# A change to a kernel

A Trainium2 kernel in raw Bass. Each change is traced through the code before it is run; then its result is given, and at the end why.

## The inputs

From the reference program:

~~~python
D_MODEL = 1024
BATCH = 1
SEQ = 256
DEPTH = 2
GRID_W = 64
CTX_LEN = 256
LN_EPS = 1e-5
D_CONV = 512
CONV_WIDTH = 31
N_Q_HEADS = 8
N_KV_HEADS = 2
HEAD_DIM = 64
WINDOW = 128
BLOCK = 128
ROPE_BASE = 10000.0
D_ATTN = N_Q_HEADS * HEAD_DIM
D_KV = N_KV_HEADS * HEAD_DIM
N_MLSTM_HEADS = 4
MLSTM_HEAD_DIM = 128
D_MLSTM = N_MLSTM_HEADS * MLSTM_HEAD_DIM
CHUNK = 64
N_GATE_COLS = 2 * 2 * N_MLSTM_HEADS
N_BRANCHES = 3
IN_SPLITS = (2 * D_CONV, D_ATTN, D_KV, D_KV, D_MLSTM, D_MLSTM, D_MLSTM, D_MLSTM, N_GATE_COLS, N_BRANCHES * D_MODEL)
D_IN = 2 * D_CONV + D_ATTN + 2 * D_KV + 4 * D_MLSTM + N_GATE_COLS + N_BRANCHES * D_MODEL
N_EXPERTS = 16
N_GROUPS = 4
EXPERTS_PER_GROUP = N_EXPERTS // N_GROUPS
TOP_K = 2
D_EXPERT = 512
kernel_name = "hybrid_conv_swa_mlstm_moe_dit"
_drawn_inputs = setup_inputs
def setup_inputs(seed: int = 0) -> dict:
    key = jax.random.key(seed)
    ks = iter(jax.random.split(key, 40))
    f32 = jnp.float32
    def nrm(shape, scale):
        return jax.random.normal(next(ks), shape, f32) * scale
    D = D_MODEL
    beta = (8.0 * DEPTH) ** -0.25
    f_bias = jnp.linspace(3.0, 6.0, N_MLSTM_HEADS, dtype=f32)
    ig_b = nrm((DEPTH, 2, N_MLSTM_HEADS), 0.1)
    fg_b = f_bias + nrm((DEPTH, 2, N_MLSTM_HEADS), 0.1)
    return {
        "x": nrm((BATCH, SEQ, D), 1.0),
        "c": nrm((BATCH, D), 1.0),
        "ctx": nrm((BATCH, CTX_LEN, D), 1.0),
        "c_ctx": nrm((D,), 1.0),
        "ln_in_g": 1.0 + nrm((D,), 0.02),
        "ln_in_b": nrm((D,), 0.02),
        "w_router": nrm((D, N_EXPERTS), D ** -0.5),
        "b_router": nrm((N_EXPERTS,), 0.01),
        "w_mod": nrm((DEPTH, D, 6 * D), D ** -0.5),
        "b_mod": nrm((DEPTH, 6 * D), 0.02),
        "w_in": nrm((DEPTH, D, D_IN), D ** -0.5),
        "conv_w": nrm((DEPTH, CONV_WIDTH, D_CONV), CONV_WIDTH ** -0.5),
        "conv_b": nrm((DEPTH, D_CONV), 0.02),
        "conv_ln_g": 1.0 + nrm((DEPTH, D_CONV), 0.02),
        "conv_ln_b": nrm((DEPTH, D_CONV), 0.02),
        "w_a_out": nrm((DEPTH, D_CONV, D), D_CONV ** -0.5),
        "attn_sink": nrm((DEPTH, N_Q_HEADS), 0.5),
        "w_b_out": nrm((DEPTH, D_ATTN, D), D_ATTN ** -0.5),
        "mlstm_gate_b": jnp.stack([ig_b, fg_b], axis=2),
        "mlstm_norm_g": 1.0 + nrm((DEPTH, D_MLSTM), 0.02),
        "w_c_out": nrm((DEPTH, D_MLSTM, D), D_MLSTM ** -0.5),
        "w_out": nrm((DEPTH, D, D), beta * D ** -0.5),
        "ln1_g": 1.0 + nrm((DEPTH, D), 0.02),
        "ln1_b": nrm((DEPTH, D), 0.02),
        "moe_w_gu": nrm((DEPTH, N_EXPERTS, D, 2 * D_EXPERT), D ** -0.5),
        "moe_w_dn": nrm((DEPTH, N_EXPERTS, D_EXPERT, D), beta * D_EXPERT ** -0.5),
        "ln2_g": 1.0 + nrm((DEPTH, D), 0.02),
        "ln2_b": nrm((DEPTH, D), 0.02),
    }
def setup_inputs(seed=0):
    import zlib
    import numpy as np
    out = dict(_drawn_inputs(seed))
    spreads = {}
    factors = {'conv_b': 6.042,
     'conv_ln_g': 7.382,
     'conv_ln_b': 8.0,
     'attn_sink': 22.82,
     'mlstm_norm_g': 7.351}
    for name, (base, spread) in spreads.items():
        noise = np.random.default_rng([zlib.crc32(name.encode()), seed]).standard_normal(out[name].shape)
        drawn = base * np.exp(spread * noise) if base else spread * noise
        out[name] = __import__('jax').numpy.asarray(drawn.astype(out[name].dtype))
    for name, factor in factors.items():
        out[name] = (out[name] * factor).astype(out[name].dtype)
    return out
~~~

## The kernel

This version passes the check below. Parts that the changes do not touch are left out, as marked.

~~~python
from contextlib import ExitStack
import numpy as np
import concourse.bass as bass
from concourse import mybir
F32 = mybir.dt.float32
ALU = mybir.AluOpType
ACT = mybir.ActivationFunctionType
AX_X = mybir.AxisListType.X
P = 128
D = 1024
KD = D // P
DEPTH = 2
S_LAT, S_CTX = 256, 256
T = S_LAT + S_CTX
TT = T // P
D_CONV, TAPS = 512, 31
PAD = TAPS // 2
CT = D_CONV // P
NQ, NKV, DH = 8, 2, 64
NH, MH = 4, 128
WINDOW, GRID_W, ROPE_BASE = 128, 64, 10000.0
NE, NG, EPG, DE, TOP_K = 16, 4, 4, 512, 2
FT = DE // P
EPS = 1e-5
ALPHA = (2.0 * DEPTH) ** 0.25
A_SCALE = DH ** -0.5
K_SCALE = MH ** -0.5
NEG = -1e30
NS = 6
SLOT = KD * 256
BANKS = 8
ROTATED = 7
MOD_BANK = 7
CAP = P // 2
NX = KD + FT
MAX_BLOCKS = 32
NO_ROW = float(8 * T)
C_A, C_Q, C_K, C_V = 0, 1024, 1536, 1664
C_MQ, C_MK, C_MV, C_MO, C_MG, C_BG = 1792, 2304, 2816, 3328, 3840, 3856
SH1, SC1, G1, SH2, SC2, G2 = 0, 8, 16, 24, 32, 40
N_MOD = 6 * KD
UNITS = [(h, d) for h in range(NH) for d in range(2)]
def token_tiles(layer):
    return TT if layer < DEPTH - 1 else S_LAT // P
def attention_units(layer):
    return [(qt, h) for qt in range(token_tiles(layer)) for h in range(NQ)]
def key_range(qt):
    return (0, T) if qt < S_LAT // P else (S_LAT, T)
MOD_GROUPS = [
    [(0, u) for u in range(4)],
    [(0, u) for u in range(4, 12)],
    [(1, u) for u in (0, 1, 2, 3, 6, 7, 8, 9, 11)],
    [(1, u) for u in (4, 5, 10)],
]
MOD_HALVES = [[(m, u, half) for m, u in group for half in range(2)] for group in MOD_GROUPS]
MOD_ORDER = [x for halves in MOD_HALVES for x in halves]
MOD_AT = 2 * max(len(group) for group in MOD_GROUPS) - 2
PREP_STEP = 4
TOKENS_STEP = 6
def mod_group(m, u):
    return next(g for g, group in enumerate(MOD_GROUPS) if (m, u) in group)
# ... lines 62 to 65 left out
MOD_SPOTS = ([("mqk", t) for t in range(8)] + [("mv", c, h) for c in range(2) for h in range(2)]
# ... lines 67 to 72 left out
def scan_ranges(s, d, n):
# ... lines 74 to 76 left out
    elif s == 1:
        full = [] if d == 0 else [(0, P)]
    elif s == 2:
# ... lines 80 to 83 left out
def scan_tiles(t, d):
    return [s for s in range(TT) if s == t or any(a <= t * P < b for a, b in scan_ranges(s, d, T))]
# ... lines 86 to 93 left out
def blocks(layer):
    tokens = token_tiles(layer) * P
    return (TOP_K * tokens - NE) // CAP + NE
# ... lines 97 to 105 left out
def psum_order():
    order = [("c",), ("prep",)]
    order += [("tr1", 0, 0, k) for k in range(KD // 2)]
    order += [("tr1", 0, 1, k) for k in range(2)] + [("modt", 0)]
    for l in range(DEPTH):
# ... lines 111 to 117 left out
        order += [("mqk", l, t) for t in range(8)]
# ... lines 119 to 138 left out
        order += [("bga", l, 0), ("bgb", l, 0), ("bgc", l, 0)]
        order += [("yc", l, h) for h in range(NH)]
        for j in range(KD):
            order += [(b, l, j) for b in ("bga", "bgb", "bgc")] if j else []
            order += [(b, l, j) for b in ("ya", "yb", "yc_")]
        order += [("g1", l, c) for c in range(nt)]
        order += [("out", l, c, h) for h in range(nt // 2) for c in range(4)]
        for h in range(nt // 2):
            order += [("tr2", l, h, k) for k in range(KD // 2)]
            order += [("router", l, h)]
            order += [("scores", l)] if h == nt // 2 - 1 else []
            order += [("nat", l, t, c) for t in (2 * h, 2 * h + 1) for c in range(2)]
        order += [("g2", l, c) for c in range(nt)]
        order += [("count", l)]
        order += [("table", l)]
        order += [("modt", 3)] if l == 0 else []
    return order, {key: (n % ROTATED, n // ROTATED) for n, key in enumerate(order)}
def route_constants():
    p = np.arange(P)[:, None]
    blocks_from = np.broadcast_to(CAP * np.arange(MAX_BLOCKS + 1)[None, :], (P, MAX_BLOCKS + 1))
    place_in_block = np.broadcast_to(np.arange(P)[None, :] % CAP, (P, P))
    token = p + P * np.arange(TT)[None, :]
    rows = [np.stack([token + 1, 2 * token + c + 1, 0 * token], 2).reshape(P, 3 * TT) for c in range(2)]
    return np.concatenate([blocks_from, place_in_block, *rows, p // CAP - 2], 1).astype(np.float32)
def host_constants():
    nf = DH // 4
    inv = ROPE_BASE ** (-np.arange(nf, dtype=np.float32) / np.float32(nf))
    pos = np.arange(S_LAT)
    row, col = pos // GRID_W, pos % GRID_W
    d = np.arange(P) % DH
    ang = np.where((d < DH // 2)[:, None], row[None, :], col[None, :]).astype(np.float32) * inv[d % nf][:, None]
    second = (d % (2 * nf)) >= nf
    cos, sin = np.cos(ang), np.where(second[:, None], np.sin(ang), -np.sin(ang))
    partner = np.arange(P) + np.where(second, -nf, nf)
    perm = np.zeros((P, P), np.float32)
    perm[partner, np.arange(P)] = 1.0
    q = np.arange(S_LAT).reshape(2, P, 1)
    k = np.arange(T).reshape(1, 1, T)
    band = np.where((np.abs(q - k) <= WINDOW) | (k >= S_LAT), 0.0, NEG).astype(np.float32).transpose(1, 0, 2)
    s, t = np.arange(P)[:, None], np.arange(P)[None, :]
    tri = np.stack([np.where(s <= t, 0.0, NEG), np.where(s >= t, 0.0, NEG)], 1).astype(np.float32)
    return {
        "k_ident": np.eye(P, dtype=np.float32),
        "k_perm": perm,
        "k_select": (np.arange(P)[:, None] % 32 == np.arange(32)[None, :]).astype(np.float32),
        "k_before": ((s < t) / np.float32(D_CONV)).astype(np.float32),
        "k_blocks": np.concatenate([np.arange(32), CAP * np.arange(1, 9)]).astype(np.float32),
        "k_route": route_constants(),
        "k_rope": np.stack([cos, sin], 1).astype(np.float32),
        "k_band": np.ascontiguousarray(band),
        "k_tri": np.ascontiguousarray(tri),
    }
def build(nc, a, out):
    order, place = psum_order()
    with ExitStack() as ctx:
        def sb(name, shape):
            return ctx.enter_context(nc.sbuf_tensor(name, shape, F32))
        H = sb("H", [P, TT, D])
        uT = sb("uT", [P, KD, T])
        ring = sb("ring", [P, NS, SLOT])
        arena = sb("arena", [P, KD, T])
        upad = sb("upad", [P, CT, 2, S_LAT + 2 * PAD])
        convT = sb("convT", [P, CT, T])
        qkT = sb("qkT", [P, 6, T])
        v_tok = sb("v_tok", [P, TT, NKV * DH])
        mqk = sb("mqk", [P, 8, T])
        mv_tok = sb("mv_tok", [P, TT, NH, MH + 1])
        mo_tok = sb("mo_tok", [P, TT, NH, MH])
        yab = sb("yab", [P, 8, T])
# ... lines 208 to 211 left out
        before = sb("before", [P, P])
        block_row = sb("block_row", [P, 40])
        rope = sb("rope", [P, 2, S_LAT])
        band = sb("band", [P, 2, T])
# ... lines 216 to 228 left out
        negM_tok = sb("negM_tok", [64, T])
        gate_cols = sb("gate_cols", [P, 8, 64])
        eps = sb("eps", [P, 1])
        ones_row = sb("ones_row", [64, T])
# ... lines 233 to 240 left out
        den = sb("den", [P, 3, 2])
        hstat = sb("hstat", [P, 4, TT * NH])
        r_sc = sb("r_sc", [P, TT, NE])
        r_sel = sb("r_sel", [P, TT, NE])
        r_rank = sb("r_rank", [P, TT, NE])
        r_cmp = gate_cols[:, 2, :].rearrange("p (t e) -> p t e", t=TT)
        r_hi = gate_cols[:, 3, :].rearrange("p (t g e) -> p t g e", t=TT, g=NG)
        r_gs = sb("r_gs", [P, TT, NG])
        r_grank = sb("r_grank", [P, TT, NG])
        r_gcmp = sb("r_gcmp", [P, TT, NG])
        r_sum = sb("r_sum", [P, TT])
        gates = sb("gates", [P, TT, NE])
        r_cnt = sb("r_cnt", [P, (TT + 1) * NE])
        r_blk = sb("r_blk", [P, 5, NE])
        r_over = gate_cols[:, 0:2, :].rearrange("p a (x b) -> p (a x) b", b=8)
        r_slot = sb("r_slot", [P, 2, TT])
        r_expert = sb("r_expert", [1, 32])
        x_row = ctx.enter_context(nc.sbuf_tensor("x_row", [P, MAX_BLOCKS // 2], mybir.dt.uint32))
        y_row = ctx.enter_context(nc.sbuf_tensor("y_row", [P, MAX_BLOCKS], mybir.dt.uint32))
        expert_id = ctx.enter_context(nc.sbuf_tensor("expert_id", [1, 32], mybir.dt.int32))
        blocks_to = ctx.enter_context(nc.sbuf_tensor("blocks_to", [1, NE], mybir.dt.int32))
        n_blocks = [blocks(l) for l in range(DEPTH)]
        n_pairs = [block_pairs(l) for l in range(DEPTH)]
        us = nc.dram_tensor("us", [T, D], F32).ap()
        ys = nc.dram_tensor("ys", [T * TOP_K * 2, 512], F32).ap()
        cw_rows = arena[0:TAPS, 0:DEPTH, :]
        small_rows = arena[0:N_MOD + 12, 2, 0:DEPTH * P].rearrange("r (l c) -> r l c", l=DEPTH)
        c_rows = arena[0:16, 3, 0:P]
        norm_rows = arena[0:32 * DEPTH, 4, 0:P]
        flat = arena[:, :, :].rearrange("p a b -> p (a b)")
        sq = flat[:, 0:CT * T].rearrange("p (a b) -> p a b", a=CT)
        grow = arena
        s_buf = arena
        w_buf = arena
        merged = arena
        u_nat = flat.rearrange("p (a b) -> p a b", a=TT)
        y_tok = [buf.rearrange("p a b -> p (a b)")[:, u * 2 * D:(u + 1) * 2 * D] for buf in (arena[:, :, :], yab[:, :, :])
                 for u in range(2)]
        routing = mqk[:, :, :].rearrange("p a b -> p (a b)")
        in_place = routing[:, 0:2 * TT * P].rearrange("p (c t r) -> p c t r", c=2, t=TT)
        o = 2 * TT * P
        told = routing[:, o:o + 2 * TT * 3 * MAX_BLOCKS].rearrange("p (c t s b) -> p c t s b", c=2, t=TT, s=3)
        o += 2 * TT * 3 * MAX_BLOCKS
        from_block = routing[:, o:o + 2 * TT * (MAX_BLOCKS + 1)].rearrange("p (c t b) -> p c t b", c=2, t=TT)
        o += 2 * TT * (MAX_BLOCKS + 1)
        in_block = routing[:, o:o + 2 * TT * MAX_BLOCKS].rearrange("p (c t b) -> p c t b", c=2, t=TT)
        o += 2 * TT * MAX_BLOCKS
        r_pick = routing[:, o:o + 2 * TT * NE].rearrange("p (c t e) -> p c t e", c=2, t=TT)
        o += 2 * TT * NE
        r_blocks = routing[:, o:o + 2 * TT].rearrange("p (c t) -> p c t", c=2)
        o += 2 * TT
        r_place = routing[:, o:o + 2 * TT].rearrange("p (c t) -> p c t", c=2)
        o += 2 * TT
        table = routing[:, o:o + 3 * MAX_BLOCKS]
        o += 3 * MAX_BLOCKS
        no_row = routing[:, o:o + MAX_BLOCKS]
        o += MAX_BLOCKS
        x_row_f, y_row_f = routing[:, o:o + MAX_BLOCKS], routing[:, o + MAX_BLOCKS:o + 2 * MAX_BLOCKS]
        assert o + 2 * MAX_BLOCKS <= 7 * T
        w_slot = table[:, 2 * MAX_BLOCKS:3 * MAX_BLOCKS]
        route_row = mqk[:, 7, 0:MAX_BLOCKS + 1 + P + 6 * TT + 1]
        o = MAX_BLOCKS + 1
        block_from, place_row = route_row[:, 0:o], route_row[:, o:o + P]
        o += P
        r_told = route_row[:, o:o + 6 * TT].rearrange("p (c t s) -> p c t s", c=2, s=3)
        half_row = route_row[:, o + 6 * TT:o + 6 * TT + 1]
        x_blk = convT[:, :, :].rearrange("p a b -> p (a b)").rearrange("p (u d) -> p u d", u=2)
        xT_blk = mo_tok[:, :, :, :].rearrange("p a b c -> p (a b c)").rearrange("p (u k t) -> p u k t", u=2, k=KD)
        y_blk = qkT[:, 0:2, :]
        silu_blk = qkT[:, 2, :].rearrange("p (u c) -> p u c", u=2)
        hid_blk = qkT[:, 3, :].rearrange("p (u c) -> p u c", u=2)
        hT_blk = v_tok[:, :, :].rearrange("p a b -> p (a b)").rearrange("p (u c) -> p u c", u=2)
        ln_rows = mo_tok[:, :, :, :].rearrange("p a b c -> p (a b c)")
        ln_g, ln_b = ln_rows[:, 0:D], ln_rows[:, D:2 * D]
        g_rows = [qkT[:, 4:6, :].rearrange("p a b -> p (a b)"),
                  upad[:, :, :, :].rearrange("p a b c -> p (a b c)")[:, 0:D]]
        tri_buf = upad[:, :, :, :].rearrange("p a b c -> p (a b c)")[:, 0:2 * TT * P]\
            .rearrange("p (u s t) -> p u s t", u=2, s=TT)
        r_cover = negM_tok[0:1, 0:32 * NE].rearrange("p (b e) -> p b e", b=32)
        mod_rows = upad[:, :, :, :].rearrange("p a b c -> p (a b c)")[:, 2 * TT * P:2 * TT * P + 512]
        router_rows = upad[:, :, :, :].rearrange("p a b c -> p (a b c)")[:, 2 * TT * P:2 * TT * P + T]
        hacc = convT[:, :, :].rearrange("p t (h d) -> p t h d", h=NH)
        hsq = arena[:, 0:TT, :].rearrange("p t (h d) -> p t h d", h=NH)
        yc = qkT
        sig = mqk
        psum = [ctx.enter_context(nc.psum_tensor(f"psum{b}", [P, 512], F32)) for b in range(BANKS)]
        def sem(name):
            return ctx.enter_context(nc.semaphore(name))
        ready = [sem(f"psum_ready{b}") for b in range(ROTATED)]
        drained = [sem(f"psum_drained{b}") for b in range(ROTATED)]
        mod_used, mod_kept = sem("modulation_half_used"), sem("modulation_rows_kept")
        loaded = [sem(f"slot_loaded{s}") for s in range(NS)]
# ... lines 333 to 339 left out
        wgate_loaded = sem("wgate_loaded")
        wgate_cleared = sem("wgate_cleared")
        consts_set = sem("consts_set")
        c_ready = sem("c_ready")
        h_ready = sem("h_ready")
        ln_var, ln_std = sem("ln_var"), sem("ln_std")
        conv_ready, sq_ready, scaled_ready, ya_ready = (sem("conv_ready"), sem("conv_squares"), sem("conv_scaled"),
                                                        sem("ya_ready"))
        rope_ready = sem("rope_ready")
        yb_done = sem("attention_done")
        gate_x, gate_l, gate_m, gate_em = sem("gate_negabs"), sem("gate_softplus"), sem("gate_m"), sem("gate_exp_m")
        s_ready, p_exp, p_ready = sem("scores_ready"), sem("probs_exp"), sem("probs_ready")
        tri_ready = sem("tri_ready")
        hc_ready, hsq_ready, hvar, hstd, hn_ready = (sem("head_centered"), sem("head_squares"), sem("head_var"),
                                                     sem("head_std"), sem("head_normed"))
        merged_ready = sem("merged_ready")
        out_gates_ready = sem("output_gates_ready")
        G_BANK, D_BANK, H_BANK, X_BANK = (0, 1), (2, 3), (4, 5), (6, 7)
        pairs_ready = [sem(f"pair_transposes_ready{i}") for i in range(2)]
        pairs_drained = [sem(f"pair_transposes_drained{i}") for i in range(2)]
        up_drained = sem("block_up_drained")
        silu_ready = sem("block_silu_ready")
        hidT_ready, hidT_drained = sem("block_hidden_transposed"), sem("block_hidden_drained")
        down_drained = sem("block_down_drained")
        w_loaded = [sem(f"expert_part_loaded{x}") for x in range(NX)]
        w_used = [sem(f"expert_part_used{x}") for x in range(NX)]
        up_ready, down_ready = w_used[KD - 1], w_used[NX - 1]
        pair_loaded = [sem(f"pair_tokens_loaded{u}") for u in range(2)]
        us_stored = [sem(f"token_rows_stored{t}") for t in range(TT)]
        route_row_loaded, routed = sem("routing_constants_loaded"), sem("slot_rows_ready")
        y_stored = [sem(f"block_output_stored{u}") for u in range(2)]
        picked, counted, told_ready = sem("choices_ready"), sem("slots_ready"), sem("slots_told")
        gathered = [sem(f"outputs_gathered{t}") for t in range(TT)]
        dve_chain, act_chain, out_sent = sem("dve_chain"), sem("act_chain"), sem("out_sent")
        def bank(*key):
            return psum[place[key][0]]
        def wait_ready(eng, *key):
            eng.wait_ge(ready[place[key][0]], place[key][1] + 1)
        def wait_bank(pe, *key):
            if place[key][1] > 0:
                pe.wait_ge(drained[place[key][0]], place[key][1])
        def wait_drained(eng, *key):
            eng.wait_ge(drained[place[key][0]], place[key][1] + 1)
        def ready_of(*key):
            return ready[place[key][0]]
        def drained_of(*key):
            return drained[place[key][0]]
        blk_base = [sum(n_blocks[:l]) for l in range(DEPTH)]
        pair_base = [sum(n_pairs[:l]) for l in range(DEPTH)]
# ... lines 389 to 397 left out
        def slot8(s):
            return ring[:, s, :].rearrange("p (k n) -> p k n", k=KD)
        def slot4(s):
            return ring[:, s, :].rearrange("p (k n) -> p k n", k=FT)
        def slot_wide(s):
            return ring[:, s, :].rearrange("p (k n) -> p k n", k=4)
        stream = []
        for l in range(DEPTH):
# ... lines 406 to 408 left out
            def used_modulation(x):
                if x:
                    stream.append((("mod",) + x, mod_used, MOD_ORDER.index(x) + 1))
# ... lines 412 to 419 left out
            for c in range(4):
                used(("mqk", l, c), ("mqk", l, 2 * c + 1))
                for g in range(2):
                    used_modulation(mod_at(l, "mqk", 2 * c + g))
# ... lines 424 to 446 left out
            for x in range(NS):
                stream.append((("expert", l, x), w_used[2 * x + 1], blk_base[l] + n_blocks[l]))
        index = {key: n for n, (key, _, _) in enumerate(stream)}
        def slot_of(*key):
            return index[key] % NS
        def wait_slot(eng, *key):
            n = index[key]
            layers_before = sum(index[("expert", l, 0)] < n for l in range(DEPTH))
            eng.wait_ge(loaded[n % NS], 32 * (n // NS + 1 - layers_before))
# ... lines 456 to 491 left out
        def _(sp):
            def load(key):
                s = index[key] % NS
# ... lines 495 to 502 left out
                elif kind == "a":
# ... lines 504 to 506 left out
                elif kind == "v":
                    pairs = [(w8[:, 4 * g:4 * g + 4, 0:P], win[l][:, 4 * g:4 * g + 4, C_V:C_V + P]) for g in range(2)]
                elif kind == "kk":
# ... lines 510 to 512 left out
                    for dst, src in copies[2:4]:
                        sp.dma_start(dst, src).then_inc(k_copy_loaded, 16)
                elif kind in ("q", "mqk", "mv", "mo"):
                    c0 = {"q": C_Q, "mqk": C_MQ, "mv": C_MV, "mo": C_MO}[kind] + 256 * key[2]
                    pairs = [(w8[:, 4 * g:4 * g + 4, :], win[l][:, 4 * g:4 * g + 4, c0:c0 + 256]) for g in range(2)]
                elif kind in ("bga", "bgb", "bgc"):
                    c0 = C_BG + "abc".index(kind[2]) * D + 256 * key[2]
                    pairs = [(w8[:, 4 * g:4 * g + 4, :], win[l][:, 4 * g:4 * g + 4, c0:c0 + 256]) for g in range(2)]
                elif kind == "yab":
                    c = slice(256 * key[2], 256 * key[2] + 256)
                    pairs = [(w8[:, 4 * g:4 * g + 4, :], wbr[l][g][:, :, c]) for g in range(2)]
                elif kind == "yc":
                    c = slice(256 * key[2], 256 * key[2] + 256)
                    pairs = [(w8[:, 2 * g:2 * g + 2, :], wbr[l][2][:, 2 * g:2 * g + 2, c]) for g in range(2)]
                elif kind == "out":
                    c = slice(256 * key[2], 256 * key[2] + 256)
                    pairs = [(w8[:, 4 * g:4 * g + 4, :], wout[l][:, 4 * g:4 * g + 4, c]) for g in range(2)]
                for dst, src in pairs:
                    sp.dma_start(dst, src).then_inc(loaded[s], 16)
            def load_when_free(key):
                n = index[key]
                if n >= NS:
                    sp.wait_ge(stream[n - NS][1], stream[n - NS][2])
                load(key)
            def load_expert(l):
                gu = a["moe_w_gu"][l].rearrange("e (p k) n -> k e p n", k=KD)
                dn = a["moe_w_dn"][l].rearrange("e (q p k) n -> q k e p n", q=2, k=2)
                parts = [gu[x] for x in range(KD)] + [dn[x // 2, x % 2] for x in range(FT)]
                for e in range(NE):
                    if e == 1:
                        sp.wait_ge(counted, l + 1)
                    if e:
                        before_e = sp.value_load(blocks_to[0:1, e - 1:e], min_val=1, max_val=n_blocks[l])
                    for x in range(NX):
                        n = index[("expert", l, x // 2)]
                        if e:
                            sp.wait_ge(w_used[x], before_e + blk_base[l])
                        elif x % 2 == 0:
                            sp.wait_ge(stream[n - NS][1], stream[n - NS][2])
                        sp.dma_start(ring[:, n % NS, (x % 2) * D:(x % 2 + 1) * D], parts[x][e])\
                            .then_inc(w_loaded[x], 16)
            for dst, src in first_small:
                sp.dma_start(dst, src).then_inc(c_rows_loaded, 16)
            keys = [key for key, _, _ in stream]
            at = 0
            while at < len(keys):
                key = keys[at]
                l = key[1]
                if key[0] == "expert":
                    load_expert(l)
                    at += NS
                else:
                    load_when_free(key)
                    at += 1
            sp.wait_ge(h_ready, sum(NORM_TILES))
            sp.dma_start(out.rearrange("b (t p) d -> p (b t) d", p=P), H[:, 0:2, :]).then_inc(out_sent, 16)
            sp.wait_ge(out_sent, 16)
            for u in range(2):
                sp.wait_ge(pair_loaded[u], 16 * pairs_before(DEPTH, u))
            for x in range(NX):
                sp.wait_ge(w_loaded[x], 16 * NE * DEPTH)
        @block.gpsimd
        def _(pool):
            def load_norm_rows(w):
                pool.wait_ge(rows_used, w)
                for x, dst in (("g", ln_g), ("b", ln_b)):
                    pool.dma_start(dst, a[f"ln{2 - w % 2}_{x}"][(w - 1) // 2].partition_broadcast(P))\
                        .then_inc(ln_loaded, 16)
            def dispatch_and_collect(l):
                nt, nb, npair = token_tiles(l), n_blocks[l], n_pairs[l]
                if l:
                    for u in range(2):
                        pool.wait_ge(pair_loaded[u], 16 * pairs_before(l, u))
                for t in range(nt):
                    for h in range(2):
                        wait_drained(pool, "nat", l, t, h)
                    pool.dma_start(us[t * P:(t + 1) * P, :], u_nat[:, t, :]).then_inc(us_stored[t], 16)
                def gather_pair(p):
                    if p >= 2:
                        pool.wait_ge(pairs_ready[1], pair_base[l] + p - 1)
                    pool.indirect_dma_start(x_blk[:, p % 2, :], None, us, bass.IndirectOffsetOnAxis(x_row[:, p:p + 1], 0),
                                            bounds_check=T - 1, oob_is_err=False)\
                        .then_inc(pair_loaded[p % 2], 16)
                pool.wait_ge(routed, 2 * l + 1)
                for t in range(nt):
                    pool.wait_ge(us_stored[t], 16 * (l + 1))
                gather_pair(0)
                gather_pair(1)
                pool.wait_ge(routed, 2 * l + 2)
                if l:
                    for t in range(TT):
                        pool.wait_ge(gathered[t], 16)
                for b in range(nb):
                    if b % 2 == 0 and b // 2 + 2 < npair:
                        gather_pair(b // 2 + 2)
                    pool.wait_ge(down_drained, blk_base[l] + b + 1)
                    pool.indirect_dma_start(ys, bass.IndirectOffsetOnAxis(y_row[:, b:b + 1], 0), y_blk[:, b % 2, :], None,
                                            bounds_check=2 * TOP_K * T - 1, oob_is_err=False)\
                        .then_inc(y_stored[b % 2], 16)
                pool.wait_ge(up_ready, blk_base[l] + nb)
                load_norm_rows(2 * l + 2)
            for tile, (name, n) in enumerate((("x", S_LAT // P), ("ctx", S_CTX // P))):
                pool.dma_start(H[:, 2 * tile:2 * tile + 2, :],
                               a[name].rearrange("b (t p) d -> p (b t) d", p=P)).then_inc(x_loaded[tile], 16)
            wait_ready(pool, "gate", 0, 0)
            pool.dma_start(ln_g, a["ln_in_g"].partition_broadcast(P)).then_inc(ln_loaded, 16)
            pool.dma_start(ln_b, a["ln_in_b"].partition_broadcast(P)).then_inc(ln_loaded, 16)
            pool.wait_ge(consts_set, 1)
            for dst, src in setup:
                pool.dma_start(dst, src).then_inc(setup_loaded, 16)
            for l in range(DEPTH):
                if l:
                    wait_ready(pool, "ig", l - 1)
                else:
                    pool.wait_ge(wgate_cleared, 1)
                for typ in range(2):
                    for d in range(2):
                        c = C_MG + 8 * d + 4 * typ
                        r = 64 * typ + 32 * d
                        pool.dma_start(wgate[:, :, r:r + NH], win[l][:, :, c:c + NH]).then_inc(wgate_loaded, 16)
                pool.wait_ge(hn_ready, l + 1)
                load_norm_rows(2 * l + 1)
                pool.dma_start(route_row, a["k_route"]).then_inc(route_row_loaded, 16)
# ... lines 636 to 644 left out
        def _(pe):
# ... lines 646 to 665 left out
            for l in range(DEPTH):
                nt = token_tiles(l)
                n = nt * P
                def modulation(x):
# ... lines 670 to 673 left out
                    s = MOD_GROUPS[g].index((m, u))
# ... lines 675 to 737 left out
                by_channel(wgate, 0, T, "ig", l)
                wait_slot(pe, "kk", l)
                pe.wait_ge(k_copy_loaded, 32 * (l + 1))
                for g in range(NKV):
                    by_channel(slot8(slot_of("kk", l)), g * P, T, "qk", l, 4 + g)
# ... lines 743 to 750 left out
                for c in range(4):
                    wait_slot(pe, "mqk", l, c)
                    for g in range(2):
                        by_channel(slot8(slot_of("mqk", l, c)), g * P, n if c < 2 else T, "mqk", l, 2 * c + g)
                        modulation(mod_at(l, "mqk", 2 * c + g))
                def by_token(kind, c, tiles):
                    wait_slot(pe, kind, l, c)
                    w = slot8(slot_of(kind, l, c))
                    for h in range(tiles // 2):
# ... lines 760 to 767 left out
                        elif c == 0:
# ... lines 769 to 834 left out
                for t in range(8):
                    wait_drained(pe, "mqk", l, t)
# ... lines 837 to 839 left out
                for i in range(len(UNITS) + 2):
# ... lines 841 to 860 left out
                    if 0 <= i - 1 < len(UNITS):
                        h, d = UNITS[i - 1]
                        for s in range(TT):
                            wait_bank(pe, "st", l, i - 1, s)
                            done(mm(bank("st", l, i - 1, s)[:, 0:n], mqk[:, NH + h, s * P:(s + 1) * P],
                                    mqk[:, h, 0:n]), "st", l, i - 1, s)
# ... lines 867 to 964 left out
                wait_bank(pe, "table", l)
                for c in range(2):
                    for t in range(nt):
                        last = mm(bank("table", l)[:, 0:3 * MAX_BLOCKS], in_place[:, c, t, :],
                                  told[:, c, t, :, :].rearrange("p s b -> p (s b)"), (c, t) == (0, 0), (c, t) == (1, nt - 1))
                done(last, "table", l)
                if l == 0:
                    modulation_columns(3)
                uses = {}
                final = ("modt", 3) if l == 0 else ("table", l)
                for key in order[:order.index(final) + 1]:
                    uses[place[key][0]] = place[key][1] + 1
                for bk, use in uses.items():
                    pe.wait_ge(drained[bk], use)
                nb, npair = n_blocks[l], n_pairs[l]
                base, pbase = blk_base[l], pair_base[l]
                def pair_transposes(p):
                    u = p % 2
                    pe.wait_ge(pair_loaded[u], 16 * (pairs_before(l, u) + p // 2 + 1))
                    for i in range(2):
                        if pbase + p:
                            pe.wait_ge(pairs_drained[i], pbase + p)
                        for k in range(4):
                            last = nc.tensor.transpose(psum[X_BANK[i]][:, k * P:(k + 1) * P],
                                                       x_blk[:, u, (4 * i + k) * P:(4 * i + k + 1) * P], ident[:, :])
                        last.then_inc(pairs_ready[i], 1)
                def part(x):
                    return ring[:, index[("expert", l, x // 2)] % NS, (x % 2) * D:(x % 2 + 1) * D]
                def up(b, x, loads):
                    bank_ = psum[G_BANK[b % 2]]
                    for k in (2 * x, 2 * x + 1):
                        pe.wait_ge(w_loaded[k], loads)
                        w = part(k).rearrange("p (g n) -> p g n", g=2)
                        for q in range(2):
                            last = mm(bank_[q * CAP:(q + 1) * CAP, :],
                                      xT_blk[:, (b // 2) % 2, k, (b % 2) * CAP:(b % 2 + 1) * CAP],
                                      w[:, :, q * 256:(q + 1) * 256], k == 0, k == KD - 1)
                        last.then_inc(w_used[k], 1)
                def hidden_transposes(b):
                    pe.wait_ge(up_drained, base + b + 1)
                    if base + b >= 2:
                        pe.wait_ge(hidT_drained, base + b - 1)
                    for i in range(2):
                        last = nc.tensor.transpose(psum[H_BANK[b % 2]][:, i * P:(i + 1) * P],
                                                   hid_blk[:, b % 2, i * P:(i + 1) * P], ident[:, :])
                    last.then_inc(hidT_ready, 1)
                def down(b, loads):
                    pe.wait_ge(hidT_drained, base + b + 1)
                    if base + b >= 2:
                        pe.wait_ge(down_drained, base + b - 1)
                    for x in range(FT):
                        q, k = divmod(x, 2)
                        pe.wait_ge(w_loaded[KD + x], loads)
                        for half in range(2):
                            last = mm(psum[D_BANK[b % 2]][half * CAP:(half + 1) * CAP, :],
                                      hT_blk[:, b % 2, k * P + q * CAP:k * P + (q + 1) * CAP],
                                      part(KD + x)[:, half * 512:(half + 1) * 512], x == 0, x == FT - 1)
                        last.then_inc(w_used[KD + x], 1)
                pair_transposes(0)
                pe.wait_ge(counted, l + 1)
                loads = None
                for b in range(nb):
                    loads_before, e = loads, pe.value_load(expert_id[0:1, b:b + 1], min_val=0, max_val=NE - 1)
                    loads = e * 16 + 16 * (NE * l + 1)
                    if b % 2 == 0:
                        for i in range(2):
                            pe.wait_ge(pairs_drained[i], pbase + b // 2 + 1)
                    if base + b >= 2:
                        pe.wait_ge(up_drained, base + b - 1)
                    up(b, 0, loads)
                    if b:
                        hidden_transposes(b - 1)
                    up(b, 1, loads)
                    if b:
                        down(b - 1, loads_before)
                    up(b, 2, loads)
                    if b % 2 == 0 and b // 2 + 1 < npair:
                        pair_transposes(b // 2 + 1)
                    up(b, 3, loads)
                hidden_transposes(nb - 1)
                down(nb - 1, loads)
                pe.wait_ge(down_drained, base + nb)
        @block.scalar
        def _(act):
            chain = [0]
            def link(ins):
                chain[0] += 1
                ins.then_inc(act_chain, 1)
                act.wait_ge(act_chain, chain[0])
# ... lines 1054 to 1063 left out
            for l in range(DEPTH):
# ... lines 1065 to 1105 left out
                for t in (4, 5, 0, 1, 2, 3):
                    w = T if t >= 4 else n
# ... lines 1108 to 1113 left out
                for t in range(8):
                    w = n if t < 4 else T
                    wait_ready(act, "mqk", l, t)
                    f(mqk[:, t, 0:w], bank("mqk", l, t)[:, 0:w], ACT.Copy,
                      scale=1.0 if t < 4 else K_SCALE).then_inc(drained_of("mqk", l, t), 1)
# ... lines 1119 to 1240 left out
                base, pbase = blk_base[l], pair_base[l]
# ... lines 1242 to 1252 left out
                def output(b):
# ... lines 1254 to 1257 left out
                    f(y_blk[:, u, :], psum[D_BANK[u]][:, :], ACT.Copy, scale=w_slot[:, b:b + 1]).then_inc(down_drained, 1)
# ... lines 1259 to 1271 left out
                for t in range(nt):
                    act.dma_start(y_tok[t], ys[4 * P * t:4 * P * (t + 1), :].rearrange("(p r) d -> p (r d)", p=P))\
# ... lines 1274 to 1276 left out
        def _(dve):
            v = nc.vector
            chain = [0]
            def link(ins):
                chain[0] += 1
                ins.then_inc(dve_chain, 1)
                dve.wait_ge(dve_chain, chain[0])
# ... lines 1284 to 1346 left out
            for l in range(DEPTH):
# ... lines 1348 to 1422 left out
                def reorder(dst, src, back):
                    lat, ctx_ = (slice(0, S_LAT), slice(S_LAT, T))
                    rev_lat, rev_ctx = slice(S_LAT - 1, None, -1), slice(T - 1, S_LAT - 1, -1)
# ... lines 1426 to 1471 left out
                            ins = v.scalar_tensor_tensor(s_buf[:, b, :], bank("S", l, i)[:, :], A_SCALE, band[:, qt, :],
                                                         ALU.mult, ALU.add)
                        else:
                            ins = v.tensor_scalar(s_buf[:, b, k0:k1], bank("S", l, i)[:, k0:k1], A_SCALE, None, ALU.mult)
# ... lines 1476 to 1612 left out
                for e in range(4):
                    v.memset(r_grank[:, :, e:e + 1], float(3 - e))
                    last = v.memset(r_rank[:, :, :].rearrange("p t (g e) -> p t g e", g=NG)[:, :, :, e:e + 1], float(3 - e))
# ... lines 1616 to 1626 left out
                link(v.tensor_scalar(gr, gr, 0.5, None, ALU.is_lt))
                in_group = gr.unsqueeze(3).broadcast_to([P, nt, NG, EPG])
                v.tensor_scalar(fg, rk, 0.5, None, ALU.is_lt)
                link(v.tensor_scalar(rk, rk, 1.5, None, ALU.is_lt))
# ... lines 1631 to 1640 left out
                v.tensor_scalar(r_cnt[:, 0:(nt + 1) * NE], bank("count", l)[:, 0:(nt + 1) * NE], float(D_CONV), None,
# ... lines 1642 to 1644 left out
                nb, steps = n_blocks[l], nt * P // CAP - 1
# ... lines 1646 to 1649 left out
                v.tensor_scalar(r_blk[:, 3, :], r_blk[:, 0, :], 0.5, None, ALU.is_lt)
                link(v.tensor_scalar(r_blk[:, 4, 0:1], r_blk[:, 1, NE - 1:NE], -1.0, float(nb - NE), ALU.mult, ALU.add))
# ... lines 1652 to 1656 left out
                link(v.tensor_scalar(r_blk[:, 1, :], r_blk[:, 1, :], r_blk[:, 1, NE - 1:NE], float(nb),
                                     ALU.subtract, ALU.add))
                link(v.tensor_tensor(r_blk[:, 2, :], r_blk[:, 1, :], r_blk[:, 0, :], ALU.subtract))
                link(v.tensor_scalar(r_blk[:, 2, :], r_blk[:, 2, :], float(CAP), None, ALU.mult))
# ... lines 1661 to 1670 left out
                step = MAX_BLOCKS + 1
                link(v.tensor_tensor(from_block[:, :, 0:nt, :], r_slot[:, :, 0:nt].unsqueeze(3).broadcast_to([P, 2, nt, step]),
                                     block_from.unsqueeze(1).unsqueeze(1).broadcast_to([P, 2, nt, step]), ALU.is_ge))
                v.tensor_tensor(in_block[:, :, 0:nt, :], from_block[:, :, 0:nt, 0:MAX_BLOCKS],
                                from_block[:, :, 0:nt, 1:step], ALU.subtract)
                link(v.tensor_reduce(r_blocks[:, :, 0:nt], from_block[:, :, 0:nt, :], AX_X, ALU.add))
                link(v.scalar_tensor_tensor(r_place[:, :, 0:nt], r_blocks[:, :, 0:nt], -float(CAP), r_slot[:, :, 0:nt],
                                            ALU.mult, ALU.add))
                for c in range(2):
                    v.scalar_tensor_tensor(in_place[:, c, 0:nt, :], r_place[:, c, 0:nt].unsqueeze(2).broadcast_to([P, nt, P]),
                                           float(CAP), place_row.unsqueeze(1).broadcast_to([P, nt, P]), ALU.add, ALU.is_equal)
                    last = v.tensor_tensor(told[:, c, 0:nt, :, :],
                                           in_block[:, c, 0:nt, :].unsqueeze(2).broadcast_to([P, nt, 3, MAX_BLOCKS]),
                                           r_told[:, c, 0:nt, :].unsqueeze(3).broadcast_to([P, nt, 3, MAX_BLOCKS]), ALU.mult)
                last.then_inc(told_ready, 1)
                v.tensor_copy(blocks_to[:, :], r_blk[0:1, 1, :])
                link(v.tensor_tensor(r_cover[:, :, :], block_row[0:1, 0:32].unsqueeze(2).broadcast_to([1, 32, NE]),
                                     r_blk[0:1, 1:2, :].broadcast_to([1, 32, NE]), ALU.is_ge))
                link(v.tensor_reduce(r_expert[:, :], r_cover[:, :, :], AX_X, ALU.add))
                v.tensor_copy(expert_id[:, :], r_expert[:, :]).then_inc(counted, 1)
                wait_ready(dve, "table", l)
                v.tensor_copy(table, bank("table", l)[:, 0:3 * MAX_BLOCKS]).then_inc(drained_of("table", l), 1)
                wait_drained(dve, "table", l)
                if l:
                    for u in range(2):
                        dve.wait_ge(y_stored[u], 16 * stores_before(l, u))
                link(v.tensor_scalar(no_row, table[:, 0:MAX_BLOCKS], 0.5, NO_ROW, ALU.is_lt, ALU.mult))
                link(v.scalar_tensor_tensor(x_row_f, table[:, 0:MAX_BLOCKS], -1.0, no_row, ALU.add, ALU.add))
                v.tensor_copy(x_row[0:CAP, :], x_row_f[0:CAP, 0:MAX_BLOCKS:2])
                v.tensor_copy(x_row[CAP:P, :], x_row_f[CAP:P, 1:MAX_BLOCKS:2]).then_inc(routed, 1)
                link(v.tensor_scalar(no_row, no_row, half_row, None, ALU.add))
                link(v.scalar_tensor_tensor(y_row_f, table[:, MAX_BLOCKS:2 * MAX_BLOCKS], 2.0, no_row, ALU.mult, ALU.add))
                v.tensor_copy(y_row[:, :], y_row_f).then_inc(routed, 1)
                if l == 0:
                    modulation(3)
                gain_and_bias(2 * l + 1)
                base, pbase, npair = blk_base[l], pair_base[l], n_pairs[l]
                def pair_copy(p):
                    dve.wait_ge(pairs_ready[1], pbase + p + 1)
                    if p >= 2:
                        dve.wait_ge(up_ready, base + 2 * p - 2)
                    v.tensor_copy(xT_blk[:, p % 2, 4:8, :], psum[X_BANK[1]][:, :].rearrange("p (k t) -> p k t", k=4))\
                        .then_inc(pairs_drained[1], 1)
                def hidden(b):
                    u = b % 2
                    dve.wait_ge(silu_ready, base + b + 1)
                    if b >= 2:
                        dve.wait_ge(hidT_ready, base + b - 1)
                    v.tensor_tensor(hid_blk[:, u, :].rearrange("p (k c) -> p c k", k=2),
                                    psum[G_BANK[u]][:, 256:512].rearrange("p (c k) -> p c k", k=2),
                                    silu_blk[:, u, :].rearrange("p (c k) -> p c k", k=2), ALU.mult)\
                        .then_inc(up_drained, 1)
                def hidden_copy(b):
                    dve.wait_ge(hidT_ready, base + b + 1)
# ... lines 1725 to 1737 left out
                for h in range(nt // 2):
                    for t in (2 * h, 2 * h + 1):
                        dve.wait_ge(gathered[t], 16 * (l + 1))
                        y = y_tok[t][:, 0:D]
                        link(v.tensor_tensor(y, y, y_tok[t][:, D:2 * D], ALU.add))
# ... lines 1743 to 1745 left out
INPUTS = ["x", "c", "ctx", "c_ctx", "ln_in_g", "ln_in_b", "w_router", "b_router", "w_mod", "b_mod", "w_in", "conv_w",
          "conv_b", "conv_ln_g", "conv_ln_b", "w_a_out", "attn_sink", "w_b_out", "mlstm_gate_b", "mlstm_norm_g",
          "w_c_out", "w_out", "ln1_g", "ln1_b", "moe_w_gu", "moe_w_dn", "ln2_g", "ln2_b"]
def kernel(**inputs):
# ... lines 1750 to 1753 left out
    host = {name: np.ascontiguousarray(inputs[name]) for name in INPUTS}
    host.update(host_constants())
    for name, value in host.items():
        arrays[f"in_{name}"] = value
        aps[name] = nc.dram_tensor(f"in_{name}", value.shape, mybir.dt.from_np(value.dtype), kind="ExternalInput").ap()
    out = nc.dram_tensor("out", (1, S_LAT, D), F32, kind="ExternalOutput").ap()
# ... lines 1760 to 1762 left out
~~~

## The check

Each version is built for the chip and then run in the instruction-level simulator with its race detector on. The run must end, and the outputs must be finite and agree with the reference within bounds. A version can fail by a data race, a semaphore race, a deadlock, NaN or inf, wrong values, a read of memory that it has not written, or a refusal by the build. The simulator fills memory that was never written with NaN and refuses most reads of bytes that still belong to an earlier tile.

## Change 1, to the kernel above

~~~diff
--- before.py
+++ after.py
@@ -34,7 +34,6 @@
 CAP = P // 2
 NX = KD + FT
 MAX_BLOCKS = 32
-NO_ROW = float(8 * T)
 C_A, C_Q, C_K, C_V = 0, 1024, 1536, 1664
 C_MQ, C_MK, C_MV, C_MO, C_MG, C_BG = 1792, 2304, 2816, 3328, 3840, 3856
 SH1, SC1, G1, SH2, SC2, G2 = 0, 8, 16, 24, 32, 40
@@ -159,7 +158,7 @@
     place_in_block = np.broadcast_to(np.arange(P)[None, :] % CAP, (P, P))
     token = p + P * np.arange(TT)[None, :]
     rows = [np.stack([token + 1, 2 * token + c + 1, 0 * token], 2).reshape(P, 3 * TT) for c in range(2)]
-    return np.concatenate([blocks_from, place_in_block, *rows, p // CAP - 2], 1).astype(np.float32)
+    return np.concatenate([blocks_from, place_in_block, *rows, p // CAP - 2, 4 * T + p - p // CAP + 2], 1).astype(np.float32)
 def host_constants():
     nf = DH // 4
     inv = ROPE_BASE ** (-np.arange(nf, dtype=np.float32) / np.float32(nf))
@@ -262,7 +261,7 @@
         n_blocks = [blocks(l) for l in range(DEPTH)]
         n_pairs = [block_pairs(l) for l in range(DEPTH)]
         us = nc.dram_tensor("us", [T, D], F32).ap()
-        ys = nc.dram_tensor("ys", [T * TOP_K * 2, 512], F32).ap()
+        ys = nc.dram_tensor("ys", [T * TOP_K * 2 + P, 512], F32).ap()
         cw_rows = arena[0:TAPS, 0:DEPTH, :]
         small_rows = arena[0:N_MOD + 12, 2, 0:DEPTH * P].rearrange("r (l c) -> r l c", l=DEPTH)
         c_rows = arena[0:16, 3, 0:P]
@@ -298,12 +297,12 @@
         x_row_f, y_row_f = routing[:, o:o + MAX_BLOCKS], routing[:, o + MAX_BLOCKS:o + 2 * MAX_BLOCKS]
         assert o + 2 * MAX_BLOCKS <= 7 * T
         w_slot = table[:, 2 * MAX_BLOCKS:3 * MAX_BLOCKS]
-        route_row = mqk[:, 7, 0:MAX_BLOCKS + 1 + P + 6 * TT + 1]
+        route_row = mqk[:, 7, 0:MAX_BLOCKS + 1 + P + 6 * TT + 2]
         o = MAX_BLOCKS + 1
         block_from, place_row = route_row[:, 0:o], route_row[:, o:o + P]
         o += P
         r_told = route_row[:, o:o + 6 * TT].rearrange("p (c t s) -> p c t s", c=2, s=3)
-        half_row = route_row[:, o + 6 * TT:o + 6 * TT + 1]
+        half_row, spare_row = (route_row[:, o + 6 * TT + i:o + 6 * TT + i + 1] for i in range(2))
         x_blk = convT[:, :, :].rearrange("p a b -> p (a b)").rearrange("p (u d) -> p u d", u=2)
         xT_blk = mo_tok[:, :, :, :].rearrange("p a b c -> p (a b c)").rearrange("p (u k t) -> p u k t", u=2, k=KD)
         y_blk = qkT[:, 0:2, :]
@@ -590,8 +589,7 @@
                 def gather_pair(p):
                     if p >= 2:
                         pool.wait_ge(pairs_ready[1], pair_base[l] + p - 1)
-                    pool.indirect_dma_start(x_blk[:, p % 2, :], None, us, bass.IndirectOffsetOnAxis(x_row[:, p:p + 1], 0),
-                                            bounds_check=T - 1, oob_is_err=False)\
+                    pool.indirect_dma_start(x_blk[:, p % 2, :], None, us, bass.IndirectOffsetOnAxis(x_row[:, p:p + 1], 0))\
                         .then_inc(pair_loaded[p % 2], 16)
                 pool.wait_ge(routed, 2 * l + 1)
                 for t in range(nt):
@@ -606,8 +604,7 @@
                     if b % 2 == 0 and b // 2 + 2 < npair:
                         gather_pair(b // 2 + 2)
                     pool.wait_ge(down_drained, blk_base[l] + b + 1)
-                    pool.indirect_dma_start(ys, bass.IndirectOffsetOnAxis(y_row[:, b:b + 1], 0), y_blk[:, b % 2, :], None,
-                                            bounds_check=2 * TOP_K * T - 1, oob_is_err=False)\
+                    pool.indirect_dma_start(ys, bass.IndirectOffsetOnAxis(y_row[:, b:b + 1], 0), y_blk[:, b % 2, :], None)\
                         .then_inc(y_stored[b % 2], 16)
                 pool.wait_ge(up_ready, blk_base[l] + nb)
                 load_norm_rows(2 * l + 2)
@@ -1694,11 +1691,11 @@
                 if l:
                     for u in range(2):
                         dve.wait_ge(y_stored[u], 16 * stores_before(l, u))
-                link(v.tensor_scalar(no_row, table[:, 0:MAX_BLOCKS], 0.5, NO_ROW, ALU.is_lt, ALU.mult))
-                link(v.scalar_tensor_tensor(x_row_f, table[:, 0:MAX_BLOCKS], -1.0, no_row, ALU.add, ALU.add))
+                v.tensor_scalar(x_row_f, table[:, 0:MAX_BLOCKS], -1.0, 0.0, ALU.add, ALU.max)
+                link(v.tensor_scalar(no_row, table[:, 0:MAX_BLOCKS], 0.5, None, ALU.is_lt))
                 v.tensor_copy(x_row[0:CAP, :], x_row_f[0:CAP, 0:MAX_BLOCKS:2])
                 v.tensor_copy(x_row[CAP:P, :], x_row_f[CAP:P, 1:MAX_BLOCKS:2]).then_inc(routed, 1)
-                link(v.tensor_scalar(no_row, no_row, half_row, None, ALU.add))
+                link(v.tensor_scalar(no_row, no_row, spare_row, half_row, ALU.mult, ALU.add))
                 link(v.scalar_tensor_tensor(y_row_f, table[:, MAX_BLOCKS:2 * MAX_BLOCKS], 2.0, no_row, ALU.mult, ALU.add))
                 v.tensor_copy(y_row[:, :], y_row_f).then_inc(routed, 1)
                 if l == 0:
~~~

### Trace

1. The hunks in order.
- `NO_ROW` goes.
- `route_constants` gains a last column, `4 * T + p - p // CAP + 2`.
- DRAM `ys` grows from 2048 to 2176 rows of 512.
- `route_row` on `mqk[:, 7]` grows by one column, and `spare_row` names it beside `half_row`.
- The gather into `x_blk` and the scatter into `ys` lose `bounds_check` and `oob_is_err`.
- On the Vector engine, `x_row_f` becomes max(table - 1, 0), `no_row` a plain 0/1 flag, and the second use becomes `no_row * spare_row + half_row`.
No semaphore or PSUM bank is altered.

2. Does the constant array fit its view? The host columns are 33 + 128 + 12 + 12 + 1 + 1 = 187. The view is 32 + 1 + 128 + 24 + 2 = 187. With `o` = 33 + 128 = 161, `half_row` is column 185 and `spare_row` is column 186. Both are inside the 512 columns of `mqk[:, 7]`, and the scratch assertion stops at 7*T. The shapes agree. `pool.dma_start(route_row, a["k_route"])` writes the new column in the same DMA, with the same completion, as the columns already used. The generator that makes the two names is unpacked on its own line, before `o` could change. `p` is (128, 1), so the concatenated column has the right shape.

3. Is `NO_ROW` still read? Its only printed use was the replaced `tensor_scalar`. Nothing printed depends on it now.

4. Values of `x_row`. A filled place holds token + 1, giving token, 0..511. An empty place holds 0, giving -1 and then 0. The maximum in layer 0 is 511 against `us` with 512 rows; layer 1 names 0..255. Row 0 is written by the `us` store of t = 0, and `pool.wait_ge(us_stored[t], 16 * (l + 1))` precedes `gather_pair(0)`. Without a bounds check no index leaves the tensor. Repeated source rows are allowed, since a source may repeat. Before layer 1 overwrites `us`, the pool waits on `pair_loaded[u]` for all earlier gathers. This closes.

5. Values of `y_row`. For a filled place, 2 * (2*token + c + 1) + half_row gives 4*token + 2c for p < 64 and one more for p >= 64; the maximum is 4*511 + 2 + 1 = 2047. For an empty place, 0 + (2048 + p - p//64 + 2) + (p//64 - 2) = 2048 + p. At p = 0 this is 2048; at p = 64 it is 2048 + 64 - 1 + 2 + 1 - 2 = 2112; at p = 127 it is 2175. The bound 2176 holds, and fp32 is exact here. Within one scatter every destination is distinct, so the Trainium skill's rule on repeated indices inside one indirect DMA is met.

6. Vector operands. Two [P, 1] pointer scalars must share a dtype; both are F32 views of `mqk`. `-1.0, 0.0` with `ALU.add, ALU.max` are immediates on an SBUF input. All are legal by the printed facts.

7. Vector order. `x_row_f` is written without `link`, then `no_row` is written with `link`. The `x_row` copies read `x_row_f` after the wait on the second instruction. The Vector queue is strict FIFO, so the linked instruction's completion comes after that of `x_row_f`, with one instruction between as well. The next `no_row` update reads a linked value. `y_row_f` follows another `link`, and the copy follows a third. No stale read is found.

8. Effect on data. An empty place now carries token 0's row in `x_blk`, not leftover bytes. `w_slot` is 0 there, so `output(b)` scales a finite product to 0. The readers take `ys[4 * P * t:4 * P * (t + 1), :]`, t up to 3, which ends at row 2047. Spare rows are never read, and the filled rows are unchanged. Wrong values and NaN have no path here.

9. Do two scatters now name the same DRAM bytes? Formerly an empty place had an index of at least 4094, above the bound 2047, and wrote nothing. Each filled place belongs to one (token, choice), so scatters wrote disjoint rows. Now every empty place p writes row 2048 + p whatever b is. Layer 0 has `(1024 - 16) // 64 + 16` = 31 blocks, 1984 places for 1024 choices, so 960 are empty. At most 16 blocks could be full, leaving at least 15 others. Places fill from 0 upward within a block, so non-full blocks share their top place. Adjacent blocks with shared empty places are expected, and wholly empty ones share all 128 rows.

10. Does anything order scatter b before b + 1? First trip: `pool.wait_ge(down_drained, blk_base[l] + 1)`, scatter 0, increment on `y_stored[0]`. Second: a wait for `down_drained` 2, scatter 1, increment on `y_stored[1]`. The pool has no wait on `y_stored` in the loop. `output(1)` fills `y_blk[:, 1, :]`, a different half from the one scatter 0 reads, so buffer reuse asks nothing of scatter 0. Middle trip, b = 10: reuse of `y_blk[:, 0, :]` needs scatter 8 finished, not scatter 9. Last trip, b = 30: the same, with 28 against 29. The opening waits of `output(b)` are left out; the two parity semaphores fit a wait two blocks back, but that line is unseen.

11. Could the shared pool queue supply the order? The Trainium skill's DMA page, under two DMAs through the same engine, states that a later descriptor's completion does not mean an earlier one's write has landed, and that only the completion semaphore orders them. Scatters 0 and 1 both write, for instance, row 2175 with no printed completion wait between. The bytes are zeros both times and nobody reads them, but they are still two unordered writes to one DRAM range.

12. Across layers: the Vector engine waits `y_stored[u]` for all layer 0 scatters before the layer 1 `routed` increments, and the pool waits `routed` before its first scatter there. That pair is ordered.

13. Weighing. The shapes, indices, bounds, arithmetic and values all hold. The one new exposure is write against write on `ys` rows 2048..2175 between neighbouring scatters, which the old skipped indices avoided. If the detector follows the real rows and does not treat pool-queue DMAs as ordered, it should report this in layer 0. If it exempts them, or the omitted lines wait for the previous scatter, the version would pass. The forecast leans to a data race, with a sizeable chance of passing.

Verdict before the run: it fails with a data race (chance of passing: 42 in 100).

### Result

The version failed with a data race.

~~~text
RaceCondition: Single-core race (core 0)
WRITE(ys) without proper synchronization with prior op WRITE(ys) that updates block_output_stored0 to 16, but this WRITE only waited on block_output_stored0 >= 0. Both are SDMA packets (numbered per (queue, engine) ring, over the whole run, in the order their producers registered them): prior is packet #38 on SWDGE queue 0 (qPoolDynamic) engine 0; current is packet #39 on SWDGE queue 0 (qPoolDynamic) engine 0: same ring (engine 0), but no packet from #38 up to (not including) #39 carries DMB or WB, and a bit on the later packet itself orders nothing before it. Remedy: DMB or WB on the earlier  [cut]
Prior Instruction I-1582 :  PL DMACopy out=[dt.float32@ys_set:[[512, 2176], [1, 512]]] in=[dt.float32@qkT_set:[[3072, 128], [1, 512]], dt.uint32@y_row_set:[[32, 128], [1, 1]], R[Pool_last_index_1580]] queue=qPoolDynamic mode=Copy oob_is_err=True cce_op=AluOpType.bypass single_packet=False ant_dge_precooked=False  update:S[block_output_stored0]+=16
Current Instruction I-1586 :  PL DMACopy out=[dt.float32@ys_set:[[512, 2176], [1, 512]]] in=[dt.float32@qkT_set+512:[[3072, 128], [1, 512]], dt.uint32@y_row_set+1:[[32, 128], [1, 1]], R[Pool_last_index_1584]] queue=qPoolDynamic mode=Copy oob_is_err=True cce_op=AluOpType.bypass single_packet=False ant_dge_precooked=False  update:S[block_output_stored1]+=16
~~~

## Trying a fix

Steps 9 to 11 found it: I-1582 is scatter 0, packet #38 on `block_output_stored0`; I-1586 is scatter 1, packet #39, having waited only for 0. Their spare rows overlap in `ys`. The remedy text is cut. Each scatter needs its predecessor's completion; none is left to inference.

~~~diff
--- before.py
+++ after.py
@@ -605,4 +605,8 @@
                         gather_pair(b // 2 + 2)
                     pool.wait_ge(down_drained, blk_base[l] + b + 1)
+                    if b:
+                        u = (b - 1) % 2
+                        stores = sum((n_blocks[k] + 1 - u) // 2 for k in range(l)) + (b + 1) // 2
+                        pool.wait_ge(y_stored[u], 16 * stores)
                     pool.indirect_dma_start(ys, bass.IndirectOffsetOnAxis(y_row[:, b:b + 1], 0), y_blk[:, b % 2, :], None)\
                         .then_inc(y_stored[b % 2], 16)
~~~

Scatter 1 waits for 16 on `y_stored[0]`, scatter 2 for 16 on `y_stored[1]`, and so on. Layer 0 leaves 256 and 240, so layer 1 starts from 16 and 15 stores. Its first scatter stays ordered through `routed`. Every awaited scatter is already issued, so no cycle arises, and later increments follow the wait. The main risk is a fault hidden in the new gathers or values; the trace found none. Chance of passing: 90 in 100.

The patched version passed the check.

The run confirms that the wait on `y_stored` closes the reported pair and that the 16 and 15 stores per layer 0 parity deadlock nothing; it was not run on a chip. For the check this cures the fault and keeps the whole change, but gives up overlap between scatters. Spare rows of each block's own, in `y_row_f` and a larger `ys`, would keep it (not run). That scatters 0 and 1 share rows rests partly on left-out lines.

## Why change 1 failed

The deciding rule is on the DMA page of the Trainium skill: two DMAs through the same engine are not ordered in their writes, and the completion semaphore is what orders them. Before the change no such wait was needed. An empty place got index 4094 or 4095, and `bounds_check=2 * TOP_K * T - 1, oob_is_err=False` skipped it, so scatters wrote only rows of their own.

A chip's result would not suffer, by the code (not run): the shared rows receive products with a zero weight, and the reads end at row 2047.

On a chip. Only the checker objects to this; by the code and the pages no harm to the result on a chip follows (not run).

The trace in hindsight. The trace's forecast was right, and by the true cause; steps 9 to 11 decided it and hold. Recounted: 187 constant columns, 31 blocks, 960 empty places, index 2048 + p up to 2175, and 4094 as the lowest old index. Step 10 left the opening of `output(b)` open; the message settles that no wait there ordered this pair. Step 13's doubt whether the detector exempts pool-queue DMAs is settled too, for two writes such as these: it does not. Step 11's example, row 2175, stays likely, since the message names no row. The patched version passed with the spare rows kept, which bears out that the missing order was the fault.

To carry over. When skipped out-of-bounds indices of a scatter are replaced by real dump rows, check that rows are distinct across all scatters in flight, not just within one, or that a completion wait stands between them.
